# A change to a kernel

A Trainium2 kernel in raw Bass. Each change is traced through the code before it is run; then its result is given, and at the end why.

## The inputs

From the reference program:

~~~python
D_MODEL = 2048
BATCH = 1
SEQ = 512
DEPTH = 1
DEC_BATCH = 8
DEC_SEQ = 4
PAST_LEN = 2048
PAGE_SIZE = 128
HEAD_DIM = 128
NSA_HEADS = D_MODEL // (2 * HEAD_DIM)
NSA_KV_HEADS = 2
NSA_GROUP = NSA_HEADS // NSA_KV_HEADS
NSA_WIDTH = NSA_HEADS * HEAD_DIM
NSA_BLOCK = 64
NSA_TOP_N = 16
NSA_WINDOW = 512
GDN_HEADS = D_MODEL // (2 * HEAD_DIM)
GDN_WIDTH = GDN_HEADS * HEAD_DIM
GDN_CONV = 4
GDN_CHUNK = 64
MIX_WIDTH = NSA_WIDTH + GDN_WIDTH
D_FF = (11 * D_MODEL) // 4
FFN_CONV = 3
KV_COLS = NSA_KV_HEADS * 2 * HEAD_DIM
IN_COLS = NSA_WIDTH + 3 * KV_COLS + 3 * NSA_HEADS + 4 * GDN_WIDTH + 2 * GDN_HEADS
DN_ALPHA = (2 * DEPTH) ** 0.25
DN_BETA = (8 * DEPTH) ** -0.25
LN_EPS = 1e-5
NORM_EPS = 1e-6
NEG = -1e30
FORCE = 1e4
SLC_QBLOCK = 64
WIN_QBLOCK = 128
kernel_name = 'hybrid_nsa_gdn_decoder_step'
F32 = jnp.float32
~~~

The reference program's inputs, by name, type and shape:

~~~text
x_prompt: float32 [1, 512, 2048]
x_sample: float32 [8, 4, 2048]
cache_cmp_kv: float32 [1, 160, 128, 2, 2, 128]
cache_slc_kv: float32 [1, 160, 128, 2, 2, 128]
cache_win_kv: float32 [1, 8, 512, 2, 2, 128]
state_gdn: float32 [1, 8, 8, 128, 128]
state_gdn_conv: float32 [1, 8, 3, 3072]
state_ffn_conv: float32 [1, 8, 2, 5632]
page_table: int32 [8, 16]
w_in: float32 [1, 2048, 6696]
w_o: float32 [1, 2048, 2048]
cmp_pe: float32 [1, 64, 2, 128]
cmp_w1: float32 [1, 2, 8192, 128]
cmp_w2: float32 [1, 2, 128, 128]
gdn_conv_w: float32 [1, 4, 3072]
gdn_a_log: float32 [1, 8]
gdn_dt_bias: float32 [1, 8]
gdn_norm_g: float32 [1, 128]
ln1_g: float32 [1, 2048]
ln1_b: float32 [1, 2048]
ffn_w_up: float32 [1, 2048, 11264]
ffn_conv_w: float32 [1, 3, 5632]
ffn_w_down: float32 [1, 5632, 2048]
ln2_g: float32 [1, 2048]
ln2_b: float32 [1, 2048]
~~~

## The kernel

This version passes the check below. Parts that the changes do not touch are left out, as marked.

~~~python
import numpy as np
import concourse.bass as bass
# ... lines 3 to 8 stand in the diff
AX = mybir.AxisListType.X
P = 128
DM = 2048
SEQ = 512
# ... lines 13 to 18 stand in the diff
HD = 128
H, KVH = 8, 2
GRP = H // KVH
# ... lines 22 to 26 left out
KT = DM // P
FF = 11 * DM // 4
FT = FF // P
QT = SEQ // P
KVC = KVH * 2 * HD
# ... lines 32 to 35 left out
O_AB = O_Z + GH * HD
G_FIRST = O_GATE // 512
G_ALL = (O_AB - 3 * H) // 512
ALPHA = 2.0 ** 0.25
# ... lines 40 to 84 left out
class Count:
    def __init__(self, eng, sem, base=0):
        self.eng, self.sem, self.base, self.n = eng, sem, base, 0
    def link(self, ins):
# ... lines 89 to 94 stand in the diff
        held = []
        def sem(name):
            held.append(nc.alloc_semaphore(name=name))
            return held[-1]
# ... lines 99 to 102 left out
        def sb(ctx, name, shape, dt=F32):
            return ctx.enter_context(nc.sbuf_tensor(name, shape, dt))
        def banks(ctx, name):
            return [ctx.enter_context(nc.psum_tensor(f"{name}{i}", [P, 512], F32)) for i in range(8)]
# ... lines 107 to 110 left out
        CS = sb(top, "consts", [P, C_N])
        GAB = sb(top, "gab", [P, QT + 1, 40])
        def cst(name, rows=P):
# ... lines 114 to 119 stand in the diff
        c_sem = sem("consts_in")
        with ExitStack() as ph:
            xn = sb(ph, "x_nat", [P, QT + 1, DM])
            ps = banks(ph, "a")
            x_in, tr, ev_v, ev_a = (sem(n) for n in ("x_in", "x_tr", "x_ev_v", "x_ev_a"))
            block = ph.enter_context(nc.Block())
            @block.sync
            def _(sp):
                sp.dma_start(CS[:, :], C_dram[:, 0:C_N]).then_inc(c_sem, 16)
                sp.dma_start(xn[:, 0:QT, :], A["x_prompt"][0].rearrange("(t p) d -> p t d", p=P)).then_inc(x_in, 16)
                sp.dma_start(xn[0:NS, QT, :], A["x_sample"].rearrange("b t d -> (b t) d")).then_inc(x_in, 16)
                sp.wait_ge(ev_v, 10)
                sp.wait_ge(ev_a, 10)
            @block.tensor
            def _(pe):
                pe.wait_ge(c_sem, 16)
                pe.wait_ge(x_in, 32)
                for u in range(20):
                    tt, kg = u // 4, u % 4
                    n = P if tt < QT else NS
                    if u >= 8:
                        pe.wait_ge(ev_v if u % 2 == 0 else ev_a, (u - 8) // 2 + 1)
# ... lines 142 to 154 left out
            def _(dve):
                evac(dve, nc.vector.tensor_copy, 0, ev_v)
            @block.scalar
            def _(act):
                evac(act, nc.scalar.copy, 1, ev_a)
# ... lines 160 to 171 stand in the diff
            block = ph.enter_context(nc.Block())
            @block.sync
            def _(sp):
                for n in range(4):
                    sp.dma_start(W[:, n], W_in[:, :, n * P:(n + 1) * P]).then_inc(w_in[n], 16)
                sp.dma_start(S_xt.rearrange("k p n -> p k n"), XT[:]).then_inc(gs, 16)
                sp.dma_start(WG[:, :, 0:24], W_in[:, :, O_GATE:O_QKV]).then_inc(wg, 16)
                sp.dma_start(WG[:, :, 24:40], W_in[:, :, O_AB:O_AB + 16]).then_inc(wg, 16)
                sp.dma_start(par[:, 0, :], A["gdn_a_log"].partition_broadcast(P)[:, 0, :]).then_inc(small, 16)
                sp.dma_start(par[:, 1, :], A["gdn_dt_bias"].partition_broadcast(P)[:, 0, :]).then_inc(small, 16)
# ... lines 182 to 202 stand in the diff
                    n = P if tt < QT else NS
                    for k in range(KT):
                        last = nc.tensor.matmul(ps[4 if tt < QT else 5][0:n, (tt % QT) * 40:(tt % QT) * 40 + 40], XT[:, k, tt * P:tt * P + n], WG[:, k],
                                                start=k == 0, stop=k == KT - 1)
# ... lines 207 to 221 stand in the diff
                    act.wait_ge(st_out[n], 16 * G_ALL + 16)
                ch = Count(act, ach)
# ... lines 224 to 230 left out
                nc.scalar.activation(GAB[:, 0:QT, 0:24], GAB[:, 0:QT, 0:24], ACT.Sigmoid)
                nc.scalar.activation(GAB[0:NS, QT, 0:24], GAB[0:NS, QT, 0:24], ACT.Sigmoid).then_inc(smd, 1)
# ... lines 233 to 240 stand in the diff
                for rows, tiles in ((P, range(QT)), (NS, [QT])):
                    a, b = tiles[0], tiles[-1] + 1
# ... lines 243 to 248 left out
                for rows, tiles in ((P, range(QT)), (NS, [QT])):
# ... lines 250 to 253 left out
                    ch.link(nc.vector.scalar_tensor_tensor(GAB[0:rows, a:b, 24:32], v[:, :, 0:8], -1.0, ea, ALU.mult, ALU.mult))
        main.close()
# ... lines 256 to 267 stand in the diff
                sp.wait_ge(ev_v, 8)
                sp.wait_ge(ev_a, 7)
                for i in range(3):
                    cols = slice(i * KVC, (i + 1) * KVC)
                    sp.dma_start(O[2 + i][0, 0].rearrange("(t p) g c d -> p t (g c d)", p=P), NAT[:, 0:QT, cols]).then_inc(out, 16)
                    if i < 2:
                        sp.dma_start(O[8 + i][0].rearrange("b t g c d -> (b t) (g c d)"), NAT[0:NS, QT, cols]).then_inc(out, 16)
                    else:
                        for b in range(B):
                            sp.dma_start(O[10][0, b, WIN - T:WIN].rearrange("t g c d -> t (g c d)"),
                                         NAT[b * T:(b + 1) * T, QT, cols]).then_inc(out, 16)
                sp.wait_ge(out, 16 * (2 * B + 5))
            @block.tensor
            def _(pe):
                pe.wait_ge(kv_in, 16)
                for u in range(15):
                    tt, i = u // 3, u % 3
                    n = P if tt < QT else NS
                    if u >= 8:
                        pe.wait_ge(ev_v if u % 2 == 0 else ev_a, (u - 8) // 2 + 1)
# ... lines 288 to 293 stand in the diff
                    n = P if tt < QT else NS
                    eng.wait_ge(tr, u + 1)
                    copy(NAT[0:n, tt, i * KVC:(i + 1) * KVC], ps[u % 8][0:n, :]).then_inc(s, 1)
            @block.vector
            def _(dve):
                evac(dve, nc.vector.tensor_copy, 0, ev_v)
# ... lines 300 to 305 stand in the diff
        top.enter_context(att)
        CK = sb(att, "ck", [P, B, NB, KVH])
        CV = sb(att, "cv", [NB, B, KVH, HD])
# ... lines 309 to 311 left out
        with ExitStack() as ph:
# ... lines 313 to 321 left out
            xn_in = [sem(f"xn_in{i}") for i in range(RG)]
            w_in4, pn_in, tr, ev_a, ev_v, acc, peb, hid, ckv, out4, pt_in = (sem("c_" + n) for n in (
# ... lines 324 to 329 left out
            def _(sp):
                sp.dma_start(PT[:, :], A["page_table"].rearrange("(o b) n -> o (b n)", o=1)).then_inc(pt_in, 16)
                sp.dma_start(XN[:, 0:NX - 1], O[2][0, 0].rearrange("(q t) g c d -> t q (g c d)", t=PAGE)).then_inc(pn_in, 16)
                for n in range(2):
                    for g in range(KVH):
                        sp.dma_start(XN[n * BLK:(n + 1) * BLK, NX - 1, g * 2 * HD:(g + 1) * 2 * HD],
                                     A["cmp_pe"][0].rearrange("t c d -> t (c d)")).then_inc(pn_in, 16)
                for c in range(2):
                    sp.dma_start(W1[:, c], A["cmp_w1"][0, c].rearrange("(t d) e -> d t e", d=HD)).then_inc(w_in4, 16)
                sp.dma_start(W2[:], A["cmp_w2"][0].rearrange("c e d -> e c d")).then_inc(w_in4, 16)
# ... lines 340 to 438 left out
        with ExitStack() as ph:
            lo, hi = AT["dist"][0], AT["slope"][1]
# ... lines 441 to 465 left out
            def _(sp):
                sp.dma_start(CP[:, :], C_dram[:, lo:hi]).then_inc(kv_in, 16)
                for i in range(2):
                    for g in range(KVH):
                        r = R_KV + KVC * (i + 1) + g * 2 * HD
                        sp.dma_start(K[:, i, g], S_proj[r:r + P, 0:SEQ]).then_inc(kv_in, 16)
                        sp.dma_start(V[:, :, i, g, :], O[3 + i][0, 0, :, g, 1].rearrange("(t p) d -> p t d", p=P)).then_inc(kv_in, 16)
                sp.dma_start(Q[:, :], S_proj[0:P, 0:SEQ]).then_inc(q_in, 16)
                with sp.Fori(1, H) as h:
                    sp.wait_ge(s_ready, h * NJ)
                    sp.dma_start(Q[:, :], S_proj[bass.ds(h * P, P), 0:SEQ]).then_inc(q_in, 16)
                sp.wait_ge(o_out, 2 + H * QT)
# ... lines 478 to 547 left out
            def _(dve):
# ... lines 549 to 560 left out
                with dve.Fori(0, H) as h:
# ... lines 562 to 565 left out
                    for j in range(NJ + 1):
                        if j < NJ:
# ... lines 568 to 573 left out
                            ins = nc.vector.scalar_tensor_tensor(s, ps[j % 3][:, 0:w], SCALE, bias, ALU.mult, ALU.add)
# ... lines 575 to 583 left out
        with ExitStack() as ph:
            lo, hi = AT["ali_s"][0], AT["same_q"][1]
# ... lines 586 to 656 left out
            def _(gp):
                nc.gpsimd.memset(GR[:], 0.0).then_inc(gz, 1)
                nc.gpsimd.memset(QS[:], 0.0).then_inc(gz, 1)
# ... lines 660 to 770 left out
            def _(dve):
# ... lines 772 to 778 left out
                def chunk(G, c):
                    dve.wait_ge(s_task, G * NT + UN * (c + 1) + 4)
                    dst = SW[:, 0:WIN] if c == 4 else SC[:, c * 512:(c + 1) * 512]
                    bias = cp("ali_w", 0, WIN) if c == 4 else cp("ali_s", c * 512, (c + 1) * 512)
                    nc.vector.scalar_tensor_tensor(dst, ps[2 + c % 2][:, :], SCALE, bias, ALU.mult, ALU.add).then_inc(s_free, 1)
# ... lines 784 to 844 left out
        CW = 3 * GH * HD
        NL = 7
        QC = QT
        with ExitStack() as ph:
            lo, hi = AT["upto"][0], AT["s_batch"][1]
# ... lines 850 to 855 left out
            RAW = sb(ph, "conv_rows", [3 * B + 4, CW])
            CB = sb(ph, "conv_cols", [P, 3, GH, 3 * B + 4])
            E = sb(ph, "ext", [P, 3, SEQ + 3])
            ES = sb(ph, "ext_s", [P, 3, B, T + 3])
            CT = sb(ph, "conv_out", [P, 3, TOK])
            TAIL = sb(ph, "conv_tail", [P, 3, 3 + 3 * B])
            TO = sb(ph, "conv_tail_rows", [3 + 3 * B, 3, HD])
# ... lines 863 to 896 left out
            SN = sb(ph, "states_new", [P, B, HD])
# ... lines 898 to 910 left out
            def col(tile, rows, h, off=0, tiles=slice(0, QT)):
# ... lines 912 to 914 left out
            def _(sp):
# ... lines 916 to 919 left out
                with sp.Fori(0, GH) as h:
# ... lines 921 to 925 left out
                    cols = bass.ds(h * HD, HD)
# ... lines 927 to 935 left out
            def _(gp):
                nc.gpsimd.memset(E[:, :, 0:3], 0.0).then_inc(s7("zero"), 1)
                gp.wait_ge(s7("c_in"), 64)
                def load(h):
                    for i in range(3):
                        q = QKV[:, i, bass.ds(h, 1)]
                        gp.dma_start(E[:, i, 3:], q[:, :, 0:SEQ].rearrange("p o n -> p (o n)")).then_inc(s7("e_in"), 16)
                        gp.dma_start(ES[:, i, :, 3:], q[:, :, SEQ:].rearrange("p o (b t) -> p (o b) t", t=T)).then_inc(s7("e_in"), 16)
# ... lines 944 to 1132 left out
            def _(dve):
                dve.sem_inc(s7("fin"), 1)
# ... lines 1135 to 1151 left out
                with dve.Fori(0, GH) as h:
# ... lines 1153 to 1156 left out
                    for j in range(4):
                        for i in range(3):
                            w = CB[:, i, h1, 3 * B + j]
                            o, x = CT[:, i, 0:SEQ], E[:, i, j:j + SEQ]
                            os_, xs = CT[:, i, SEQ:].rearrange("p (b t) -> p b t", t=T), ES[:, i, :, j:j + T]
# ... lines 1162 to 1170 left out
                    nc.vector.tensor_copy(TAIL[:, :, 3:].rearrange("p i (b j) -> p i b j", j=3), ES[:, :, :, T:T + 3]).then_inc(s7("conv"), 1)
# ... lines 1172 to 1221 left out
                    for l in range(1, NL):
# ... lines 1223 to 1227 left out
                        if l < NL - 1:
                            nc.vector.tensor_tensor(ttf, ttf, ps[3][:, :], ALU.subtract)
                            nc.vector.tensor_tensor(tif, tif, ps[2][:, :], ALU.subtract).then_inc(s7("inv"), 1)
                        else:
                            nc.vector.tensor_tensor(ttf, ttf, ps[3][:, :], ALU.subtract).then_inc(s7("inv_end"), 1)
# ... lines 1233 to 1249 left out
                    for k in range(2):
                        half = SN[:, 4 * k:4 * k + 4].rearrange("p b v -> p (b v)")
# ... lines 1252 to 1264 left out
                    out = MIX[:, bass.ds(h + H, 1)]
                    nc.vector.scalar_tensor_tensor(out[:, :, 0:SEQ].rearrange("p o n -> p (o n)"), ps[0][:, :], NG_[:, 0:1], ZT[:, 0:SEQ], ALU.mult, ALU.mult)
# ... lines 1267 to 1273 stand in the diff
                MU = sb(ph, tag + "_mu", [P, TOK])
                RS = sb(ph, tag + "_rs", [P, TOK])
                GB = sb(ph, tag + "_gb", [P, 2, KT])
# ... lines 1277 to 1282 stand in the diff
                    with nc.allow_non_contiguous_dma("small columns"):
# ... lines 1284 to 1289 stand in the diff
                        nc.tensor.matmul(ps[0][:, :], cst("ones"), X[:, k, 0:SEQ], start=k == 0, stop=k == KT - 1)
                        last = nc.tensor.matmul(ps[1][:, 0:NS], cst("ones"), X[:, k, SEQ:], start=k == 0, stop=k == KT - 1)
                    last.then_inc(su, 1)
                    for k in range(KT):
                        pe.wait_ge(sq, k + 1)
                        nc.tensor.matmul(ps[2][:, :], cst("ones"), SQ[:, k % NQ, 0:SEQ], start=k == 0, stop=k == KT - 1)
                        nc.tensor.matmul(ps[3][:, 0:NS], cst("ones"), SQ[:, k % NQ, SEQ:], start=k == 0, stop=k == KT - 1).then_inc(vs, 1)
                @block.vector
                def _(dve):
# ... lines 1299 to 1302 left out
                    for k in range(KT):
                        nc.vector.tensor_tensor(X[:, k], X[:, k], MU[:], ALU.subtract).then_inc(ce, 1)
                    dve.wait_ge(vs, KT)
                    nc.vector.tensor_scalar(RS[:, 0:SEQ], ps[2][:, :], 1.0 / DM, 1e-5, ALU.mult, ALU.add)
                    c.link(nc.vector.tensor_scalar(RS[:, SEQ:], ps[3][:, 0:NS], 1.0 / DM, 1e-5, ALU.mult, ALU.add))
                    nc.vector.reciprocal(RS[:], RS[:]).then_inc(va, 1)
# ... lines 1309 to 1314 stand in the diff
                        act.wait_ge(ce, k + 1)
                        if k >= NQ:
                            act.wait_ge(vs, k - NQ + 1)
                        nc.scalar.activation(SQ[:, k % NQ], X[:, k], ACT.Square).then_inc(sq, 1)
                    act.wait_ge(va, 1)
                    nc.scalar.activation(RS[:], RS[:], ACT.Sqrt).then_inc(rs, 1)
                    act.wait_ge(gb_in, 32)
# ... lines 1322 to 1431 stand in the diff
                    for k in range(4):
                        last = nc.tensor.transpose(ps[6 + q % 2][0:2 + SR, k * P:(k + 1) * P], TL[:, q * 4 + k], ident)
# ... lines 1434 to 1470 stand in the diff
                            else:
# ... lines 1472 to 1528 stand in the diff
            tr, ev_v, ev_a, out = (sem("y_" + n) for n in ("tr", "ev_v", "ev_a", "out"))
            block = ph.enter_context(nc.Block())
            @block.sync
            def _(sp):
                for t in range(QT + 1):
                    sp.wait_ge(ev_v, 2 * t + 2)
                    sp.wait_ge(ev_a, 2 * t + 2)
                    if t < QT:
                        sp.dma_start(O[0][0, t * P:(t + 1) * P, :], YN[:, t]).then_inc(out, 16)
                    else:
                        sp.dma_start(O[1].rearrange("b t d -> (b t) d"), YN[0:NS, t]).then_inc(out, 16)
                sp.wait_ge(out, 16 * (QT + 1))
            @block.tensor
            def _(pe):
                for u in range(20):
                    tt, kg = u // 4, u % 4
                    n = P if tt < QT else NS
                    if u >= 8:
                        pe.wait_ge(ev_v if u % 2 == 0 else ev_a, (u - 8) // 2 + 1)
                    for k in range(4):
                        last = nc.tensor.transpose(ps[u % 8][0:n, k * P:(k + 1) * P], HT[:, kg * 4 + k, tt * P:tt * P + n], ident)
                    last.then_inc(tr, 1)
            def rows_evac(eng, copy, par, s):
                for u in range(par, 20, 2):
# ... lines 1553 to 1555 left out
                    copy(YN[0:n, tt, kg * 512:(kg + 1) * 512], ps[u % 8][0:n, :]).then_inc(s, 1)
            @block.vector
            def _(dve):
                rows_evac(dve, nc.vector.tensor_copy, 0, ev_v)
            @block.scalar
            def _(act):
                rows_evac(act, nc.scalar.copy, 1, ev_a)
# ... lines 1563 to 1585 left out
~~~

## The check

Each version is built for the chip and then run in the instruction-level simulator with its race detector on. The run must end, and the outputs must be finite and agree with the reference within bounds. A version can fail by a data race, a semaphore race, a deadlock, NaN or inf, wrong values, a read of memory that it has not written, or a refusal by the build. The simulator fills memory that was never written with NaN and refuses most reads of bytes that still belong to an earlier tile.

## Change 1, to the kernel above

~~~diff
--- before.py
+++ after.py
@@ -3,6 +3,7 @@
 from concourse import mybir
 from contextlib import ExitStack
 F32 = mybir.dt.float32
+F32R = mybir.dt.float32r
 I32 = mybir.dt.int32
 ACT = mybir.ActivationFunctionType
 ALU = mybir.AluOpType
@@ -13,6 +14,8 @@
 B, T = 8, 4
 NS = B * T
 TOK = SEQ + NS
+HT2 = TOK // 2
+SP2 = SEQ - HT2
 PAST, PAGE = 2048, 128
 NPG = PAST // PAGE
 NPOOL = B * NPG * 5 // 4
@@ -89,6 +92,12 @@
         self.n += 1
         ins.then_inc(self.sem, 1)
         self.eng.wait_ge(self.sem, self.base + self.n)
+def product(nc, banks2, wh, wl, xh, xl, start, stop):
+    for i, (w, x) in enumerate(((wh, xh), (wh, xl), (wl, xh))):
+        for half in range(2):
+            last = nc.tensor.matmul(banks2[half][:, 0:HT2], w, x[:, half * HT2:(half + 1) * HT2],
+                                    start=start and i == 0, stop=stop and i == 2)
+    return last
 def build(nc, A, O, C_dram, AT):
     top = ExitStack()
     with top:
@@ -114,6 +123,8 @@
             a, b = AT[name]
             return CS[0:rows, a:b]
         ident = cst("ident")
+        SR = 2 * B
+        FB = sb(top, "ffn_cols", [P, FT, SR + 3])
         main = ExitStack()
         top.enter_context(main)
         XT = sb(main, "xt", [P, KT, TOK])
@@ -160,12 +171,17 @@
         W_in = A["w_in"][0].rearrange("(k p) n -> p k n", p=P)
         with ExitStack() as ph:
             W = sb(ph, "w_ring", [P, 4, KT, P])
+            WH = sb(ph, "w_hi", [P, 2, KT, P], F32R)
+            WL = sb(ph, "w_lo", [P, 2, KT, P], F32R)
+            XH = sb(ph, "x_hi", [P, KT, TOK], F32R)
+            XL = sb(ph, "x_lo", [P, KT, TOK], F32R)
             WG = sb(ph, "w_small", [P, KT, 40])
             ST = sb(ph, "stage", [P, 4, TOK])
             tmp = sb(ph, "g_tmp", [P, QT + 1, 16])
             par = sb(ph, "g_par", [P, 2, GH])
             ps = banks(ph, "b")
             w_in = [sem(f"w_in{i}") for i in range(4)]
+            wh, wl, xh, xl = (sem(n) for n in ("w_hi_r", "w_lo_r", "x_hi_r", "x_lo_r"))
             st_out = [sem(f"st_out{i}") for i in range(4)]
             acc, ev, wg, sm, smd, small, gs = (sem(n) for n in ("acc", "acc_ev", "wg_in", "sm_ps", "sm_done", "par_in", "gs_out"))
             dch, ach, sx = (sem(n) for n in ("ch2_v", "ch2_a", "sm_exp"))
@@ -182,21 +198,22 @@
                 for lo, hi, off in ((1, G_FIRST, 0), (G_FIRST, G_ALL, 24)):
                     with sp.Fori(lo, hi) as g:
                         for n in range(4):
-                            sp.wait_ge(acc, g * 4 + n - 3)
+                            sp.wait_ge(wl, g * 4 + n - 3)
                             sp.dma_start(W[:, n], W_in[:, :, bass.ds(g * 512 + (n * P + off), P)]).then_inc(w_in[n], 16)
                 sp.wait_ge(smd, 1)
                 sp.dma_start(S_gate[:, :], GAB[0:NS, QT, 0:24]).then_inc(gs, 16)
                 sp.wait_ge(gs, 32)
             @block.tensor
             def _(pe):
+                pe.sem_inc(acc, 2)
+                pe.wait_ge(xl, 1)
                 with pe.Fori(0, G_ALL) as g:
                     for n in range(4):
-                        pe.wait_ge(w_in[n], g * 16 + 16)
+                        pe.wait_ge(wl, g * 4 + n + 1)
                         pe.wait_ge(ev, g * 4 + n + 1)
-                        a, b = ps[2 * (n % 2)], ps[2 * (n % 2) + 1]
                         for k in range(KT):
-                            nc.tensor.matmul(a[:, :], W[:, n, k], XT[:, k, 0:SEQ], start=k == 0, stop=k == KT - 1)
-                            last = nc.tensor.matmul(b[:, 0:NS], W[:, n, k], XT[:, k, SEQ:TOK], start=k == 0, stop=k == KT - 1)
+                            last = product(nc, ps[2 * (n % 2):2 * (n % 2) + 2], WH[:, n % 2, k], WL[:, n % 2, k], XH[:, k], XL[:, k],
+                                           k == 0, k == KT - 1)
                         last.then_inc(acc, 1)
                 pe.wait_ge(wg, 32)
                 for tt in range(QT + 1):
@@ -207,15 +224,16 @@
                 last.then_inc(sm, 1)
             @block.scalar
             def _(act):
+                nc.scalar.copy(XH[:, 0:KT // 2], XT[:, 0:KT // 2]).then_inc(xh, 1)
                 act.sem_inc(ev, 2)
                 for n in range(4):
                     act.sem_inc(st_out[n], 16)
                 with act.Fori(0, G_ALL) as g:
                     for n in range(4):
-                        act.wait_ge(acc, g * 4 + n + 1)
+                        act.wait_ge(acc, g * 4 + n + 3)
                         act.wait_ge(st_out[n], g * 16 + 16)
-                        nc.scalar.copy(ST[:, n, 0:SEQ], ps[2 * (n % 2)][:, :])
-                        nc.scalar.copy(ST[:, n, SEQ:TOK], ps[2 * (n % 2) + 1][:, 0:NS]).then_inc(ev, 1)
+                        nc.scalar.copy(ST[:, n, 0:HT2], ps[2 * (n % 2)][:, 0:HT2])
+                        nc.scalar.copy(ST[:, n, HT2:TOK], ps[2 * (n % 2) + 1][:, 0:HT2]).then_inc(ev, 1)
                         act.wait_ge(ev, g * 4 + n + 3)
                         act.dma_start(S_proj[bass.ds(g * 512 + n * P, P), :], ST[:, n]).then_inc(st_out[n], 16)
                 for n in range(4):
@@ -233,8 +251,22 @@
                 nc.scalar.activation(GAB[:, 0:QT, 32:40], GAB[:, 0:QT, 32:40], ACT.Sigmoid)
                 nc.scalar.activation(GAB[0:NS, QT, 32:40], GAB[0:NS, QT, 32:40], ACT.Sigmoid).then_inc(smd, 1)
                 act.wait_ge(smd, 2)
+            @block.gpsimd
+            def _(gp):
+                with gp.Fori(0, G_ALL) as g:
+                    for n in range(4):
+                        gp.wait_ge(wh, g * 4 + n + 1)
+                        nc.gpsimd.tensor_tensor(WL[:, n % 2], W[:, n], WH[:, n % 2].bitcast(F32), ALU.subtract).then_inc(wl, 1)
             @block.vector
             def _(dve):
+                nc.vector.tensor_copy(XH[:, KT // 2:], XT[:, KT // 2:]).then_inc(xh, 1)
+                dve.wait_ge(xh, 2)
+                nc.vector.tensor_tensor(XL[:], XT[:], XH[:].bitcast(F32), ALU.subtract).then_inc(xl, 1)
+                with dve.Fori(0, G_ALL) as g:
+                    for n in range(4):
+                        dve.wait_ge(w_in[n], g * 16 + 16)
+                        dve.wait_ge(acc, g * 4 + n + 1)
+                        nc.vector.tensor_copy(WH[:, n % 2], W[:, n]).then_inc(wh, 1)
                 dve.wait_ge(sm, 1)
                 dve.wait_ge(small, 32)
                 ch = Count(dve, dch)
@@ -256,12 +288,18 @@
         with ExitStack() as ph:
             KV = sb(ph, "kv_t", [P, 12, TOK])
             NAT = sb(ph, "kv_nat", [P, QT + 1, 3 * KVC])
+            RAW3 = sb(ph, "ffn_rows", [SR + 3, FF])
             ps = banks(ph, "c")
             kv_in, tr, ev_v, ev_a, out = (sem(n) for n in ("kv_in", "kv_tr", "kv_ev_v", "kv_ev_a", "kv_out"))
+            raw_in, fb_ps, fb_a = (sem(n) for n in ("raw3_in", "fb_ps", "fb_a"))
+            NF3, RF = 8, SR + 3
+            FBS = [(q * FT // NF3, (q + 1) * FT // NF3) for q in range(NF3)]
             block = ph.enter_context(nc.Block())
             @block.sync
             def _(sp):
                 sp.dma_start(KV[:], S_proj[R_KV:R_KV + 1536].rearrange("(k p) n -> p k n", p=P)).then_inc(kv_in, 16)
+                sp.dma_start(RAW3[0:SR], A["state_ffn_conv"][0].rearrange("b r c -> (b r) c")).then_inc(raw_in, 16)
+                sp.dma_start(RAW3[SR:RF], A["ffn_conv_w"][0]).then_inc(raw_in, 16)
                 for b in range(B):
                     sp.dma_start(O[10][0, b, 0:WIN - T].rearrange("t g c d -> t (g c d)"),
                                  A["cache_win_kv"][0, b, T:WIN].rearrange("t g c d -> t (g c d)")).then_inc(out, 16)
@@ -288,6 +326,13 @@
                     for k in range(4):
                         last = nc.tensor.transpose(ps[u % 8][0:n, k * P:(k + 1) * P], KV[:, i * 4 + k, tt * P:tt * P + n], ident)
                     last.then_inc(tr, 1)
+                pe.wait_ge(raw_in, 32)
+                pe.wait_ge(ev_v, 8)
+                pe.wait_ge(ev_a, 7)
+                for q, (lo, hi) in enumerate(FBS):
+                    for k in range(lo, hi):
+                        last = nc.tensor.transpose(ps[q][:, (k - lo) * RF:(k - lo + 1) * RF], RAW3[:, k * P:(k + 1) * P], ident[0:RF, 0:RF])
+                    last.then_inc(fb_ps, 1)
             def evac(eng, copy, par, s):
                 for u in range(par, 15, 2):
                     tt, i = u // 3, u % 3
@@ -300,6 +345,9 @@
             @block.scalar
             def _(act):
                 evac(act, nc.scalar.copy, 1, ev_a)
+                for q, (lo, hi) in enumerate(FBS):
+                    act.wait_ge(fb_ps, q + 1)
+                    nc.scalar.copy(FB[:, lo:hi].rearrange("p f n -> p (f n)"), ps[q][:, 0:(hi - lo) * RF]).then_inc(fb_a, 1)
         NPB = SEQ // BLK
         MIX = sb(top, "mix", [P, 2 * GH, TOK])
         att = ExitStack()
@@ -1267,7 +1315,7 @@
                     nc.vector.scalar_tensor_tensor(out[:, :, SEQ:].rearrange("p o n -> p (o n)"), ps[4][:, 0:NS], NG_[:, 0:1], ZT[:, SEQ:], ALU.mult, ALU.mult).then_inc(s7("fin"), 1)
                     nc.vector.memset(PAD7[:, :], 0.0).then_inc(s7("levels"), 1)
                     assert ch.n == LINKS, ch.n
-        def layer_norm(tag, X, OUT, g_name, b_name):
+        def layer_norm(tag, X, OUT, g_name, b_name, split):
             with ExitStack() as ph:
                 NQ = 4
                 SQ = sb(ph, tag + "_sq", [P, NQ, TOK])
@@ -1277,6 +1325,7 @@
                 ps = banks(ph, tag)
                 gb_in, su, ce, sq, vs, va, rs, sc, fin, ch = (sem(f"{tag}_{n}") for n in (
                     "gb_in", "sum", "centred", "squared", "sq_sum", "var", "rstd", "scaled", "fin", "ch"))
+                hi, lo_s, al = (sem(f"{tag}_{n}") for n in ("hi", "lo", "alpha"))
                 block = ph.enter_context(nc.Block())
                 @block.sync
                 def _(sp):
@@ -1284,6 +1333,12 @@
                         for i, name in enumerate((g_name, b_name)):
                             sp.dma_start(GB[:, i, :], A[name][0].rearrange("(k p) -> p k", p=P)).then_inc(gb_in, 16)
                     sp.wait_ge(fin, KT)
+                if split:
+                    @block.gpsimd
+                    def _(gp):
+                        for k in range(KT):
+                            gp.wait_ge(hi, k + 1)
+                            nc.gpsimd.tensor_tensor(XL[:, k], OUT[:, k], XH[:, k].bitcast(F32), ALU.subtract).then_inc(lo_s, 1)
                 @block.tensor
                 def _(pe):
                     for k in range(KT):
@@ -1309,6 +1364,10 @@
                     dve.wait_ge(rs, 1)
                     for k in range(KT):
                         nc.vector.tensor_tensor(X[:, k], X[:, k], RS[:], ALU.mult).then_inc(sc, 1)
+                    if split:
+                        for k in range(KT):
+                            dve.wait_ge(lo_s, k + 1)
+                            nc.vector.tensor_scalar(OUT[:, k], OUT[:, k], ALPHA, None, ALU.mult).then_inc(al, 1)
                 @block.scalar
                 def _(act):
                     for k in range(KT):
@@ -1322,110 +1381,155 @@
                     for k in range(KT):
                         act.wait_ge(sc, k + 1)
                         nc.scalar.activation(OUT[:, k], X[:, k], ACT.Identity, scale=GB[:, 0, k:k + 1], bias=GB[:, 1, k:k + 1]).then_inc(fin, 1)
+                        if split:
+                            act.wait_ge(fin, k + 1)
+                            nc.scalar.copy(XH[:, k], OUT[:, k]).then_inc(hi, 1)
+        XH = sb(top, "m_hi", [P, KT, TOK], F32R)
+        XL = sb(top, "m_lo", [P, KT, TOK], F32R)
         res = ExitStack()
         top.enter_context(res)
         XR = sb(res, "x_res", [P, KT, TOK])
         with ExitStack() as ph:
-            W = sb(ph, "wo_ring", [P, 4, KT, P])
+            W = sb(ph, "wo_ring", [P, 2, KT, P])
+            WH = sb(ph, "wo_hi", [P, 2, KT, P], F32R)
+            WL = sb(ph, "wo_lo", [P, 2, KT, P], F32R)
             ps = banks(ph, "h")
-            w_in = [sem(f"wo_in{i}") for i in range(4)]
-            x_in, acc, ev = sem("xr_in"), sem("o_acc"), sem("o_ev")
+            w_in = [sem(f"wo_in{i}") for i in range(2)]
+            x_in, acc, ev, wh, wl, xh, xl = (sem("o_" + n) for n in ("xr_in", "acc", "ev", "wh", "wl", "xh", "xl"))
             W_o = A["w_o"][0].rearrange("(k p) n -> p k n", p=P)
             block = ph.enter_context(nc.Block())
-            NGO = DM // 512
+            NGO = DM // 256
             @block.sync
             def _(sp):
-                for n in range(4):
+                for n in range(2):
                     sp.dma_start(W[:, n], W_o[:, :, n * P:(n + 1) * P]).then_inc(w_in[n], 16)
                 sp.dma_start(XR[:], S_xt.rearrange("k p n -> p k n")).then_inc(x_in, 16)
                 with sp.Fori(1, NGO) as g:
-                    for n in range(4):
-                        sp.wait_ge(acc, g * 4 + n - 3)
-                        sp.dma_start(W[:, n], W_o[:, :, bass.ds(g * 512 + n * P, P)]).then_inc(w_in[n], 16)
-                sp.wait_ge(ev, NGO * 4 + 2)
+                    for n in range(2):
+                        sp.wait_ge(wl, g * 2 + n - 1)
+                        sp.dma_start(W[:, n], W_o[:, :, bass.ds(g * 256 + n * P, P)]).then_inc(w_in[n], 16)
+                sp.wait_ge(ev, NGO * 2 + 2)
             @block.tensor
             def _(pe):
+                pe.sem_inc(acc, 2)
+                pe.wait_ge(xl, 1)
                 with pe.Fori(0, NGO) as g:
-                    for n in range(4):
-                        pe.wait_ge(w_in[n], g * 16 + 16)
-                        pe.wait_ge(ev, g * 4 + n + 1)
-                        a, b = ps[2 * (n % 2)], ps[2 * (n % 2) + 1]
+                    for n in range(2):
+                        pe.wait_ge(wl, g * 2 + n + 1)
+                        pe.wait_ge(ev, g * 2 + n + 1)
                         for k in range(KT):
-                            nc.tensor.matmul(a[:, :], W[:, n, k], MIX[:, k, 0:SEQ], start=k == 0, stop=k == KT - 1)
-                            last = nc.tensor.matmul(b[:, 0:NS], W[:, n, k], MIX[:, k, SEQ:TOK], start=k == 0, stop=k == KT - 1)
+                            last = product(nc, ps[2 * n:2 * n + 2], WH[:, n, k], WL[:, n, k], XH[:, k], XL[:, k], k == 0, k == KT - 1)
                         last.then_inc(acc, 1)
+            @block.scalar
+            def _(act):
+                nc.scalar.copy(XH[:], MIX[:]).then_inc(xh, 1)
+                with act.Fori(0, NGO) as g:
+                    for n in range(2):
+                        act.wait_ge(w_in[n], g * 16 + 16)
+                        act.wait_ge(acc, g * 2 + n + 1)
+                        nc.scalar.copy(WH[:, n], W[:, n]).then_inc(wh, 1)
+            @block.gpsimd
+            def _(gp):
+                with gp.Fori(0, NGO) as g:
+                    for n in range(2):
+                        gp.wait_ge(wh, g * 2 + n + 1)
+                        nc.gpsimd.tensor_tensor(WL[:, n], W[:, n], WH[:, n].bitcast(F32), ALU.subtract).then_inc(wl, 1)
             @block.vector
             def _(dve):
                 dve.sem_inc(ev, 2)
+                dve.wait_ge(xh, 1)
+                nc.vector.tensor_tensor(XL[:], MIX[:], XH[:].bitcast(F32), ALU.subtract).then_inc(xl, 1)
                 dve.wait_ge(x_in, 16)
                 with dve.Fori(0, NGO) as g:
-                    for n in range(4):
-                        dve.wait_ge(acc, g * 4 + n + 1)
-                        x = XR[:, bass.ds(g * 4 + n, 1)].rearrange("p o n -> p (o n)")
-                        nc.vector.scalar_tensor_tensor(x[:, 0:SEQ], x[:, 0:SEQ], ALPHA, ps[2 * (n % 2)][:, :], ALU.mult, ALU.add)
-                        nc.vector.scalar_tensor_tensor(x[:, SEQ:], x[:, SEQ:], ALPHA, ps[2 * (n % 2) + 1][:, 0:NS], ALU.mult, ALU.add).then_inc(ev, 1)
-        layer_norm("ln1", XR, MIX, "ln1_g", "ln1_b")
+                    for n in range(2):
+                        dve.wait_ge(acc, g * 2 + n + 3)
+                        x = XR[:, bass.ds(g * 2 + n, 1)].rearrange("p o n -> p (o n)")
+                        for half in range(2):
+                            c = slice(half * HT2, (half + 1) * HT2)
+                            last = nc.vector.scalar_tensor_tensor(x[:, c], x[:, c], ALPHA, ps[2 * n + half][:, 0:HT2], ALU.mult, ALU.add)
+                        last.then_inc(ev, 1)
+        layer_norm("ln1", XR, MIX, "ln1_g", "ln1_b", True)
         res.close()
         HT = MIX
-        ffn = ExitStack()
-        top.enter_context(ffn)
-        AC = sb(ffn, "act_t", [P, FT, TOK])
-        NF = FT // 4
-        SR = 2 * B
         with ExitStack() as ph:
-            W = sb(ph, "up_ring", [P, 4, KT, P])
-            FB = sb(ph, "ffn_cols", [P, FT, SR + 3])
+            NF = 4
+            NCH = FT // NF
+            NTASK, NUSE = 12, 12
+            FREED = {0: 1, 1: 3, 10: 5, 11: 7}
+            W = sb(ph, "f_ring", [P, 4, KT * P])
+            WH = sb(ph, "f_hi", [P, 2, KT * P], F32R)
+            WL = sb(ph, "f_lo", [P, 2, KT * P], F32R)
+            AH = sb(ph, "act_hi", [P, NF, TOK], F32R)
+            AL = sb(ph, "act_lo", [P, NF, TOK], F32R)
+            AF = sb(ph, "act_f", [P, 2, TOK])
             UE = sb(ph, "u_ext", [P, 2, SEQ + 2])
             US = sb(ph, "u_ext_s", [P, 2, B, T + 2])
             UC = sb(ph, "u_conv", [P, 2, TOK])
             TL = sb(ph, "u_tail", [P, FT, 2 + SR])
-            RAW = AC[0:SR + 3].rearrange("p f n -> p (f n)")[:, 0:FF]
-            TO = W[0:2 + SR].rearrange("p s k c -> p (s k c)")[:, 0:FF]
+            TO = W[0:2 + SR].rearrange("p s c -> p (s c)")[:, 0:FF]
             ps = banks(ph, "i")
             w_in = [sem(f"up_in{i}") for i in range(4)]
-            raw_in, fb_ps, fb, acc, ue, cv, ge, uv, z9, tl, tev, tout, ch = (sem("f_" + n) for n in (
-                "raw_in", "fb_ps", "fb", "acc", "ue", "conv", "gelu", "prod", "zero", "tail_ps", "tail_ev", "tail_out", "ch"))
+            wh, wl, used, acc, ue, cv, ge, af, ah, al, z9, rd, tl, tev, tout, ch = (sem("f_" + n) for n in (
+                "wh", "wl", "used", "acc", "ue", "conv", "gelu", "prod", "ah", "al", "zero", "read", "tail_ps", "tail_ev", "tail_out", "ch"))
             W_up = A["ffn_w_up"][0].rearrange("(k p) n -> p k n", p=P)
+            W_dn = A["ffn_w_down"][0].rearrange("(k p) n -> p k n", p=P)
             block = ph.enter_context(nc.Block())
             NTR = FT // 4
+            def up_tile(t, s):
+                return t[:, s].rearrange("p (k c) -> p k c", c=P)
+            def down_tile(t, s):
+                return t[:, s].rearrange("p (k c) -> p k c", c=512)
             @block.sync
             def _(sp):
-                sp.dma_start(RAW[0:SR], A["state_ffn_conv"][0].rearrange("b r c -> (b r) c")).then_inc(raw_in, 16)
-                sp.dma_start(RAW[SR:SR + 3], A["ffn_conv_w"][0]).then_inc(raw_in, 16)
-                for s in range(4):
-                    c = (s % 2) * FF + (s // 2) * P
-                    sp.dma_start(W[:, s], W_up[:, :, c:c + P]).then_inc(w_in[s], 16)
-                with sp.Fori(1, FT // 2) as i:
-                    for s in range(4):
-                        sp.wait_ge(acc, i * 4 + s - 3)
-                        sp.dma_start(W[:, s], W_up[:, :, bass.ds(i * 256 + ((s % 2) * FF + (s // 2) * P), P)]).then_inc(w_in[s], 16)
+                def load(c, s):
+                    if s < 8:
+                        off = (s % 2) * FF + (s // 2) * P
+                        return sp.dma_start(up_tile(W, s % 4), W_up[:, :, bass.ds(c * 512 + off, P)]).then_inc(w_in[s % 4], 16)
+                    return sp.dma_start(down_tile(W, s % 4), W_dn[:, bass.ds(c * NF, NF), (s - 8) * 512:(s - 7) * 512]).then_inc(w_in[s % 4], 16)
+                with sp.Fori(0, NCH) as c:
+                    for s in range(NTASK):
+                        sp.wait_ge(wl, c * NTASK + s + 1)
+                        load(c, s)
                 sp.wait_ge(tev, NTR)
                 sp.dma_start(O[7][0, 0], TO[0:2]).then_inc(tout, 16)
                 sp.dma_start(O[13][0].rearrange("b r c -> (b r) c"), TO[2:2 + SR]).then_inc(tout, 16)
                 sp.wait_ge(tout, 32)
+            @block.gpsimd
+            def _(gp):
+                gp.sem_inc(wl, 4)
+                with gp.Fori(0, NCH) as c:
+                    for s in range(NTASK):
+                        gp.wait_ge(wh, c * NTASK + s + 1)
+                        nc.gpsimd.tensor_tensor(WL[:, s % 2], W[:, s % 4], WH[:, s % 2].bitcast(F32), ALU.subtract).then_inc(wl, 1)
             @block.tensor
             def _(pe):
-                pe.wait_ge(raw_in, 32)
-                n = SR + 3
-                for q in range(NTR):
-                    if q >= 2:
-                        pe.wait_ge(fb, q - 1)
-                    for k in range(4):
-                        j = q * 4 + k
-                        last = nc.tensor.transpose(ps[6 + q % 2][:, k * n:(k + 1) * n], RAW[:, j * P:(j + 1) * P], ident[0:n, 0:n])
-                    last.then_inc(fb_ps, 1)
-                with pe.Fori(0, FT // 2) as i:
-                    for n in range(2):
-                        pe.wait_ge(uv, i * 2 + n + 1)
+                pe.sem_inc(acc, 3)
+                with pe.Fori(0, NCH) as c:
+                    for n in range(NF):
+                        pe.wait_ge(rd, c * NUSE + n + 1)
                         for v in range(2):
                             s = 2 * n + v
-                            pe.wait_ge(w_in[s], i * 16 + 16)
-                            a, b = ps[3 * n + v], ps[3 * n + 2]
+                            pe.wait_ge(wl, c * NTASK + s + 5)
+                            b = 4 * (n % 2) + 2 * v
                             for k in range(KT):
-                                nc.tensor.matmul(a[:, :], W[:, s, k], HT[:, k, 0:SEQ], start=k == 0, stop=k == KT - 1)
-                                last = nc.tensor.matmul(b[:, v * NS:(v + 1) * NS], W[:, s, k], HT[:, k, SEQ:TOK], start=k == 0, stop=k == KT - 1)
-                            last.then_inc(acc, 1)
-                pe.wait_ge(uv, FT + 2)
+                                last = product(nc, ps[b:b + 2], up_tile(WH, s % 2)[:, k], up_tile(WL, s % 2)[:, k], XH[:, k], XL[:, k],
+                                               k == 0, k == KT - 1)
+                            last.then_inc(used, 1)
+                    for p in range(8):
+                        s = 8 + p // 2
+                        pe.wait_ge(rd, c * NUSE + NF + p + 1)
+                        if p % 2 == 0:
+                            pe.wait_ge(wl, c * NTASK + s + 5)
+                        for k in range(NF):
+                            if p == 0:
+                                pe.wait_ge(al, c * NF + k + 1)
+                            for j in range(2):
+                                col = (p % 2) * 256 + j * P
+                                b = 4 * (p % 2) + 2 * j
+                                last = product(nc, ps[b:b + 2], down_tile(WH, s % 2)[:, k, col:col + P], down_tile(WL, s % 2)[:, k, col:col + P],
+                                               AH[:, k], AL[:, k], k == 0, k == NF - 1)
+                        last.then_inc(acc, 1)
+                pe.wait_ge(rd, NCH * NUSE + 2)
                 for q in range(NTR):
                     if q >= 2:
                         pe.wait_ge(tev, q - 1)
@@ -1434,37 +1538,55 @@
                     last.then_inc(tl, 1)
             @block.scalar
             def _(act):
-                with act.Fori(0, FT // 2) as i:
-                    for n in range(2):
-                        act.wait_ge(acc, i * 4 + 2 * n + 2)
-                        act.wait_ge(cv, i * 2 + n + 1)
-                        nc.scalar.copy(UE[:, n, 2:], ps[3 * n][:, :])
-                        nc.scalar.copy(US[:, n, :, 2:], ps[3 * n + 2][:, 0:NS].rearrange("p (b t) -> p b t", t=T)).then_inc(ue, 1)
-                        act.wait_ge(cv, i * 2 + n + 3)
-                        nc.scalar.activation(UC[:, n], UC[:, n], ACT.Gelu_apprx_tanh).then_inc(ge, 1)
+                def high(c, s):
+                    act.wait_ge(w_in[s % 4], c * 48 + (s // 4) * 16 + 16)
+                    if s in FREED:
+                        act.wait_ge(acc, c * 8 + FREED[s])
+                    else:
+                        act.wait_ge(used, c * 8 + s - 1)
+                    nc.scalar.copy(WH[:, s % 2], W[:, s % 4]).then_inc(wh, 1)
+                def chunk(c):
+                    high(c, 0)
+                    high(c, 1)
+                    for n in range(NF):
+                        high(c, 2 * n + 2)
+                        if 2 * n + 3 < 9:
+                            high(c, 2 * n + 3)
+                        b = 4 * (n % 2)
+                        act.wait_ge(used, c * 8 + 2 * n + 2)
+                        act.wait_ge(cv, c * NF + n + 1)
+                        nc.scalar.copy(UE[:, n % 2, 2:2 + HT2], ps[b][:, 0:HT2])
+                        nc.scalar.copy(UE[:, n % 2, 2 + HT2:], ps[b + 1][:, 0:SP2])
+                        nc.scalar.copy(US[:, n % 2, :, 2:], ps[b + 1][:, SP2:HT2].rearrange("p (b t) -> p b t", t=T)).then_inc(ue, 1)
+                        act.wait_ge(cv, c * NF + n + 3)
+                        nc.scalar.activation(UC[:, n % 2], UC[:, n % 2], ACT.Gelu_apprx_tanh).then_inc(ge, 1)
+                        act.wait_ge(af, c * NF + n + 1)
+                        nc.scalar.copy(AH[:, n], AF[:, n % 2]).then_inc(ah, 1)
+                    for s in range(10, NTASK):
+                        high(c, s)
+                with act.Fori(0, NCH) as c:
+                    chunk(c)
                 for q in range(NTR):
                     act.wait_ge(tl, q + 1)
                     nc.scalar.copy(TO[:, q * 512:(q + 1) * 512], ps[6 + q % 2][0:2 + SR, :]).then_inc(tev, 1)
             @block.vector
             def _(dve):
-                dve.sem_inc(uv, 2)
+                dve.sem_inc(rd, 2)
                 dve.sem_inc(cv, 2)
-                n = SR + 3
-                nc.vector.memset(UE[:, :, 0:2], 0.0)
-                for q in range(NTR):
-                    dve.wait_ge(fb_ps, q + 1)
-                    nc.vector.tensor_copy(FB[:].rearrange("p f n -> p (f n)")[:, q * 4 * n:(q + 1) * 4 * n], ps[6 + q % 2][:, 0:4 * n]).then_inc(fb, 1)
-                dve.wait_ge(fb, NTR)
-                with dve.Fori(0, FT // 2) as i:
-                    c = Count(dve, ch, i * 6)
-                    for n in range(2):
-                        j1 = bass.ds(i * 2 + n, 1)
-                        dve.wait_ge(ue, i * 2 + n + 1)
-                        c.link(nc.vector.tensor_copy(US[:, n, :, 0:2], FB[:, j1, 0:SR].rearrange("p o (b j) -> p (o b) j", j=2)))
+                nc.vector.memset(UE[:, :, 0:2], 0.0).then_inc(z9, 1)
+                dve.wait_ge(z9, 1)
+                with dve.Fori(0, NCH) as c:
+                    lk = Count(dve, ch, c * 16)
+                    for n in range(NF):
+                        m = n % 2
+                        b = 4 * m
+                        j1 = bass.ds(c * NF + n, 1)
+                        dve.wait_ge(ue, c * NF + n + 1)
+                        lk.link(nc.vector.tensor_copy(US[:, m, :, 0:2], FB[:, j1, 0:SR].rearrange("p o (b j) -> p (o b) j", j=2)))
                         for j in range(3):
                             w = FB[:, j1, SR + j]
-                            o, x = UC[:, n, 0:SEQ], UE[:, n, j:j + SEQ]
-                            os_, xs = UC[:, n, SEQ:].rearrange("p (b t) -> p b t", t=T), US[:, n, :, j:j + T]
+                            o, x = UC[:, m, 0:SEQ], UE[:, m, j:j + SEQ]
+                            os_, xs = UC[:, m, SEQ:].rearrange("p (b t) -> p b t", t=T), US[:, m, :, j:j + T]
                             if j == 0:
                                 nc.vector.tensor_scalar(o, x, w, None, ALU.mult)
                                 last = nc.vector.tensor_scalar(os_, xs, w, None, ALU.mult)
@@ -1472,57 +1594,26 @@
                                 nc.vector.scalar_tensor_tensor(o, x, w, o, ALU.mult, ALU.add)
                                 last = nc.vector.scalar_tensor_tensor(os_, xs, w, os_, ALU.mult, ALU.add)
                             if j < 2:
-                                c.link(last)
-                        nc.vector.tensor_copy(TL[:, j1, 0:2].rearrange("p o r -> p (o r)"), UE[:, n, SEQ:SEQ + 2])
-                        nc.vector.tensor_copy(TL[:, j1, 2:].rearrange("p o (b j) -> p (o b) j", j=2), US[:, n, :, T:T + 2]).then_inc(cv, 1)
-                        dve.wait_ge(ge, i * 2 + n + 1)
-                        out = AC[:, j1].rearrange("p o n -> p (o n)")
-                        nc.vector.tensor_tensor(out[:, 0:SEQ], UC[:, n, 0:SEQ], ps[3 * n + 1][:, :], ALU.mult)
-                        nc.vector.tensor_tensor(out[:, SEQ:], UC[:, n, SEQ:], ps[3 * n + 2][:, NS:2 * NS], ALU.mult).then_inc(uv, 1)
-        with ExitStack() as ph:
-            CH = 4
-            KC = FT // CH
-            W = sb(ph, "down_ring", [P, 8, KC, P])
-            ps = banks(ph, "j")
-            w_in = [sem(f"dn_in{i}") for i in range(8)]
-            used, acc, ev = sem("d_used"), sem("d_acc"), sem("d_ev")
-            W_dn = A["ffn_w_down"][0].rearrange("(k p) n -> p k n", p=P)
-            block = ph.enter_context(nc.Block())
-            NGD = DM // 256
-            @block.sync
-            def _(sp):
-                for s in range(8):
-                    sp.dma_start(W[:, s], W_dn[:, (s % CH) * KC:(s % CH + 1) * KC, (s // CH) * P:(s // CH + 1) * P]).then_inc(w_in[s], 16)
-                with sp.Fori(1, NGD) as i:
-                    for s in range(8):
-                        sp.wait_ge(used, i * 8 + s - 7)
-                        sp.dma_start(W[:, s], W_dn[:, (s % CH) * KC:(s % CH + 1) * KC, bass.ds(i * 256 + (s // CH) * P, P)]).then_inc(w_in[s], 16)
-                sp.wait_ge(ev, NGD * 2 + 2)
-            @block.tensor
-            def _(pe):
-                with pe.Fori(0, NGD) as i:
-                    for n in range(2):
-                        pe.wait_ge(ev, i * 2 + n + 1)
-                        a, b = ps[2 * n], ps[2 * n + 1]
-                        for c in range(CH):
-                            s = n * CH + c
-                            pe.wait_ge(w_in[s], i * 16 + 16)
-                            for k in range(KC):
-                                f = c * KC + k
-                                nc.tensor.matmul(a[:, :], W[:, s, k], AC[:, f, 0:SEQ], start=f == 0, stop=f == FT - 1)
-                                last = nc.tensor.matmul(b[:, 0:NS], W[:, s, k], AC[:, f, SEQ:TOK], start=f == 0, stop=f == FT - 1)
-                            last.then_inc(used, 1)
-            @block.vector
-            def _(dve):
-                dve.sem_inc(ev, 2)
-                with dve.Fori(0, NGD) as i:
-                    for n in range(2):
-                        dve.wait_ge(used, i * 8 + 4 * n + 4)
-                        x = HT[:, bass.ds(i * 2 + n, 1)].rearrange("p o n -> p (o n)")
-                        nc.vector.scalar_tensor_tensor(x[:, 0:SEQ], x[:, 0:SEQ], ALPHA, ps[2 * n][:, :], ALU.mult, ALU.add)
-                        nc.vector.scalar_tensor_tensor(x[:, SEQ:], x[:, SEQ:], ALPHA, ps[2 * n + 1][:, 0:NS], ALU.mult, ALU.add).then_inc(ev, 1)
-        ffn.close()
-        layer_norm("ln2", HT, HT, "ln2_g", "ln2_b")
+                                lk.link(last)
+                        nc.vector.tensor_copy(TL[:, j1, 0:2].rearrange("p o r -> p (o r)"), UE[:, m, SEQ:SEQ + 2])
+                        nc.vector.tensor_copy(TL[:, j1, 2:].rearrange("p o (b j) -> p (o b) j", j=2), US[:, m, :, T:T + 2]).then_inc(cv, 1)
+                        dve.wait_ge(ge, c * NF + n + 1)
+                        for half in range(2):
+                            cols = slice(half * HT2, (half + 1) * HT2)
+                            last = nc.vector.tensor_tensor(AF[:, m, cols], UC[:, m, cols], ps[b + 2 + half][:, 0:HT2], ALU.mult)
+                        last.then_inc(af, 1)
+                        dve.wait_ge(ah, c * NF + n + 1)
+                        lk.link(nc.vector.tensor_tensor(AL[:, n], AF[:, m], AH[:, n].bitcast(F32), ALU.subtract))
+                        dve.sem_inc(rd, 1)
+                        dve.sem_inc(al, 1)
+                    for p in range(8):
+                        dve.wait_ge(acc, c * 8 + p + 4)
+                        for j in range(2):
+                            for half in range(2):
+                                x = HT[:, 2 * p + j, half * HT2:(half + 1) * HT2]
+                                last = nc.vector.tensor_tensor(x, x, ps[4 * (p % 2) + 2 * j + half][:, 0:HT2], ALU.add)
+                        last.then_inc(rd, 1)
+        layer_norm("ln2", HT, HT, "ln2_g", "ln2_b", False)
         with ExitStack() as ph:
             YN = sb(ph, "y_rows", [P, QT + 1, DM])
             ps = banks(ph, "k")
~~~

### Trace

1. Hunks in order.
- Constants and `product`: HT2 = 272, SP2 = 240; three F32R matmuls into each half of a bank pair.
- `FB` moves to `top`.
- Input projection: WH/WL (2 slots), XH/XL, semaphores wh, wl, xh, xl; splits on DVE, Pool and ACT.
- KV phase: RAW3, `fb_ps`, `fb_a`; all 8 banks reused.
- `layer_norm`: new `split` branch with hi, lo, alpha.
- Output projection: 2-slot ring, same split.
- FFN: up and down fused; 12 weight tasks a chunk, 11 chunks; semaphores wh, wl, used, acc, rd, af, ah, al.
- The separate down phase and its semaphores go.

2. Are the `product` shapes legal? TOK = 544, so each half is 272 fp32 columns, 1088 bytes, inside a 2 KiB bank. One group runs per bank, with `start` on i == 0 of the first k only. UE takes 272 + 240 = 512 columns, and US takes 240..272, which is 32. Shapes agree.

3. Input projection, t = 4g + n. acc starts at 2. DVE waits acc ≥ t+1, so task t−2 is finished before WH[t%2] is rewritten. Pool waits wh ≥ t+1, and PE waits wl ≥ t+1. A reload waits `wl, g * 4 + n - 3`: at t = 4 that is wl ≥ 1, so task 0 has been read by both splitters. ACT waits acc ≥ t+3, meaning task t is done; ev holds two pairs of banks apart. XL follows xh = 2, and PE waits `xl, 1`. Ordered for t = 0, 4 and the last.

4. KV phase. `FBS` gives 5 or 6 tiles per bank, at most 6·19 = 114 columns. PE first waits ev_v 8 and ev_a 7, the full counts of 15 units, so every bank is drained. raw_in 32 is the total of its two loads. FB is written here, under the same name that the FFN reads, behind `fb_ps`.

5. Output projection, t = 2g + n. Reload waits wl ≥ t−1: t = 2 needs 1, so task 0 is split. ACT waits acc ≥ t+1, again two tasks back. DVE waits acc ≥ t+3. The last ev is 16 + 2, as `NGO * 2 + 2` asks. In ln1, ACT waits `fin, k + 1` before copying XH, Pool follows hi, and DVE scales OUT only after lo_s. The chain closes.

6. FFN space: MIX, XH, XL 104448; W, WH, WL 65536; AH, AL 17408; AF 4352; UE 4112; US 384; UC 4352; TL 3168; FB 3344; GAB 800. The sum is 207904 bytes, plus the constants, whose width C_N is left out. The Trainium skill's SBUF page gives about 208 KiB usable. The remainder of about 4,900 bytes holds two 128-column constants; the rest is unseen, so no refusal is shown.

7. FFN counters. rd starts at 2 and gains 4 + 8 = 12 = NUSE per chunk. Up n = 2 waits rd 3 (n = 0 read); down p = 0 waits 5 (n = 2 read); p = 2 waits 7 (p = 0 read). `lk` links per n are 1 + 2 + 1 = 4, so 16 a chunk, matching `c * 16`. The next chunk's AH/AL writes come behind DVE's wait acc ≥ 8c + 11, which is all eight down passes. These close.

8. Does every weight task get its high part? `high(c, 0)` and `high(c, 1)` run first. n = 0 calls 2, 3; n = 1 calls 4, 5; n = 2 calls 6, 7; n = 3 calls 8. The guard `if 2 * n + 3 < 9` at n = 3 is 9 < 9, false. Then `for s in range(10, NTASK)` calls 10 and 11. `high(c, 9)` is never called: 11 increments of wh a chunk, while Pool waits with stride NTASK = 12.

9. Chunk 0 by hand. After high(0, 8), wh = 9, and Pool does s = 8. PE runs p = 0, 1 with wl 13, so acc = 5. ACT's high(0, 10) waits `w_in[2]` ≥ 48 and acc ≥ 5, copies W[2] to WH[0], and wh = 10. That releases Pool's s = 9 wait of wh ≥ 10. Pool now executes `WL[:, 1]` = `W[:, 1]` − `WH[:, 1]`, with WH[1] still task 7.

10. Who orders that read of W[:, 1] after its load? Load 9 increments `w_in[1]` to 48. Pool never waits on w_in; its only cover is ACT's w_in wait inside `high`. The call that waits w_in[1] ≥ 48 is the missing one; high(0, 10) waited on w_in[2]. So no instruction waits for load 9 before Pool reads those bytes.

11. Could load 10's completion cover load 9 on the same SP queue? The DMA page of the Trainium skill says the ordering an author has is the DMA's own completion semaphore, and that sharing a queue is no substitute. It also says the semaphore write is strongly ordered on each SDMA engine; both loads span 128 partitions, so on silicon load 10's full count would probably imply load 9's bytes. That helps the values, but it is not a semaphore edge in the program. Load 13, into the same slot, is issued on wl ≥ 14, also without any wait on load 9.

12. Other accesses in chunk 0: Pool's WL[1] write follows ACT's used ≥ 8, so PE's task 7 is done. high(0, 11) waits acc ≥ 7, after PE has used WH[1]. WH[1] plus WL[1] still sums near W9, so coarse error is not the first sign.

13. Chunk 1. wh is 11 at the end of chunk 0, and high(1, 0) makes it 12, releasing Pool's task 11. Each later Pool task leans on the next high: task s of chunk 1 needs wh 13 + s, and high(1, s+1) supplies it. After high(1, 8), wh = 20, and Pool finishes s = 7. Pool s = 8 needs 21. ACT's next is high(1, 10), waiting acc ≥ 13, which needs p = 0, 1 of chunk 1. PE p = 0 waits wl ≥ 25, which is Pool's s = 8. ACT, PE and Pool wait in a ring: a deadlock in the second chunk on every schedule.

14. Weighing: one omission gives two faults. The unordered read of `W[:, 1]` against its DMA write comes in chunk 0; the ring of waits comes in chunk 1. A detector that follows semaphores meets the race first. If it credits same-queue DMA completion, the hang is what shows. The forecast is a data race, with deadlock close behind; a pass is nearly excluded.

Verdict before the run: it fails with a data race (chance of passing: 2 in 100).

### Result

The version deadlocked.

~~~text
DeadlockException: Deadlock detected!
simulate(): machine quiescent with 11 timeline(s) still parked — deadlock:
  Core 0: PE waits for PL, PL waits for ACT, ACT waits for PE.
  The program has branches, so an instruction said to be still to come may never run.
  Core 0: PE is stuck at I-8218 (FusedRegOps, just before kernel.py:98): f_wl (Sem195) is 24 and must be >= 25. PL I-5778 (TensorTensor, kernel.py:1503) adds 1 on each pass of its loop, and PL is stuck in that loop at I-5810; 11 more instructions would add to it.
  Core 0: PL is stuck at I-5810 (TensorTensor, kernel.py:1503): f_wh (Sem194) is 20 and must be >= 21. ACT I-7130 (TensorCopy, kernel.py:1547) adds 1 on each pass of its loop, and ACT is stuck in that loop at I-7225; 10 more instructions would add to it.
  Core 0: ACT is stuck at I-7225 (TensorCopy, kernel.py:1547): f_acc (Sem197) is 11 and must be >= 13. PE I-6704 (Matmult, kernel.py:98) adds 1 on each pass of its loop, and PE is stuck in that loop at I-8218; 7 mo
~~~

## Trying a fix

Steps 8 and 13 found it: `high(c, 9)` is never called. PL's `f_wh` 20 below 21, ACT's `f_acc` 11 below 13 and PE's `f_wl` 24 below 25 are step 13's ring. Calling task 9 at n = 3 restores twelve parts, with its `w_in[1]` wait.

~~~diff
--- before.py
+++ after.py
@@ -1551,5 +1551,5 @@
                     for n in range(NF):
                         high(c, 2 * n + 2)
-                        if 2 * n + 3 < 9:
+                        if 2 * n + 3 < 10:
                             high(c, 2 * n + 3)
                         b = 4 * (n % 2)
~~~

At n = 3 task 9 waits for `used` 8c + 8, the count that the evacuation after it needs anyway; PE reaches it with tasks 6 and 7 already split and `rd` at 12c + 4, so no new ring forms. `wh` then gains 12 a chunk, and load 9 is waited for before Pool reads it. No space is added. The later chunks, the tail transposes and ln2 had not run, so a hidden race or wrong value remains possible, though unlikely. Chance of passing: 90 in 100.

The patched version passed the check.

The run confirms that the ring is gone, and that the later chunks, tail transposes and ln2 complete within the check's bounds; the patched version was not run on a chip. It cures the fault: task 9 gets its own high part behind its own load. No part of the change is given up; the n = 3 evacuation now follows load 9's wait. The other hunks passed together, and none was tested alone.

## Why change 1 failed

When the two loops make the same number of trips, a wait that counts in strides needs a producer that adds the same stride on each trip. Here Pool's own line, `gp.wait_ge(wh, c * NTASK + s + 1)`, sets that stride. Before the change PE waited for `w_in[s]` itself at each weight use, so no third engine's schedule stood between. A chip would likely hang too (not run): the hang page of the Trainium skill lists unsatisfiable semaphore waits as a cause.

The trace in hindsight. Steps 8 and 13 reached the cause. Step 14 went wrong: "A detector that follows semaphores meets the race first." It assumed that the checker gives no credit for two loads on one SP queue. Step 11 had already noted that load 10's full count would probably imply load 9's bytes, through the strongly ordered semaphore write, so the race was uncertain. Step 13 called the ring certain "on every schedule". Ranking the certain fault above the doubtful one gives deadlock from the printed code alone.

The message names no race; whether the detector credits that order is not shown.

The doubtful access, Pool's read of `W[:, 1]` with no wait on load 9's own semaphore, is absent from the patched version: `high(c, 9)` waits for `w_in[1]` before the increment that releases Pool.

To carry over. When one engine's increments are called out of line by a guarded schedule, count them per loop trip against the consumer's stride, and follow the shortfall into the second trip. Rank a ring of waits that must close above a race that depends on how the checker orders DMAs of one queue.
